# A change to a kernel

A Trainium2 kernel in raw Bass. Each change is traced through the code before it is run; then its result is given, and at the end why.

## The inputs

From the reference program:

~~~python
D_MODEL = 2048
BATCH = 1
SEQ = 256
DEPTH = 1
N_DIFF_HEADS = 8
DIFF_QK_DIM = 64
DIFF_V_DIM = 2 * DIFF_QK_DIM
N_DSA_HEADS = 8
DSA_HEAD_DIM = 128
N_IDX_HEADS = 16
IDX_DIM = 64
INDEX_TOPK = 256
D_FF = ((8 * D_MODEL // 3 + 255) // 256) * 256
ROPE_THETA = 500000.0
ROPE_FRACTION = 4
Q_BLOCK = 128
ADA_CHUNKS = 6
RMS_EPS = 1e-6
DIFF_Q = N_DIFF_HEADS * 2 * DIFF_QK_DIM
DIFF_K = N_DIFF_HEADS * 2 * DIFF_QK_DIM
DIFF_V = N_DIFF_HEADS * DIFF_V_DIM
DSA_Q = N_DSA_HEADS * DSA_HEAD_DIM
DSA_K = DSA_HEAD_DIM
DSA_V = DSA_HEAD_DIM
IDX_Q = N_IDX_HEADS * IDX_DIM
IDX_K = IDX_DIM
IDX_W = N_IDX_HEADS
PROJ_SIZES = (DIFF_Q, DIFF_K, DIFF_V, DSA_Q, DSA_K, DSA_V, IDX_Q, IDX_K, IDX_W)
PROJ_TOTAL = sum(PROJ_SIZES)
MIX_WIDTH = DIFF_V + N_DSA_HEADS * DSA_HEAD_DIM
GRID_W = 64
N_META = 16
EPS = 1e-6
NEG_INF = -1e30
NA_HEADS = 8
NA_HEAD_DIM = 128
NA_WIN_ROWS = 8
NA_WIN_COLS = 16
NA_COL_BLOCK = 16
NA_KEY_COLS = NA_COL_BLOCK + NA_WIN_COLS
MLA_HEADS = 8
MLA_Q_RANK = 512
def setup_inputs(seed=0):
    out = dict(first_inputs(seed))
    for name, value in second_inputs(seed + 1).items():
        if name != "x":
            out[name + "_2"] = value
    return out
def setup_inputs(seed=0):
    import zlib
    import numpy as np
    out = dict(_drawn_inputs(seed))
    spreads = {}
    factors = {'g_ffn_post': 3.429,
     'lambda_q1': 8.0,
     'na_q_g_2': 3.783,
     'na_k_g_2': 3.006,
     'na_meta_bias_2': 11.905,
     'mla_cq_g_2': 4.405,
     'mla_q_g_2': 4.319,
     'mla_k_g_2': 4.763,
     'conv_b_2': 30.433,
     'na_rpb_2': 5.655,
     'na_out_g_2': 2.758,
     'mla_out_g_2': 2.79,
     'ffn_norm_g_2': 4.083}
    for name, (base, spread) in spreads.items():
        noise = np.random.default_rng([zlib.crc32(name.encode()), seed]).standard_normal(out[name].shape)
        drawn = base * np.exp(spread * noise) if base else spread * noise
        out[name] = __import__('jax').numpy.asarray(drawn.astype(out[name].dtype))
    for name, factor in factors.items():
        out[name] = (out[name] * factor).astype(out[name].dtype)
    return out
~~~

## The kernel

This version passes the check below. Parts that the changes do not touch are left out, as marked.

~~~python
from contextlib import ExitStack
import math
import numpy as np
import concourse.bass as bass
from concourse import mybir
from concourse.alu_op_type import AluOpType as ALU
F32 = mybir.dt.float32
F32R = mybir.dt.float32r
I32 = mybir.dt.int32
ACT = mybir.ActivationFunctionType
AX = mybir.AxisListType.X
P = 128
D = 2048
KT = D // P
S = 256
META = 16
N2 = S + META
# ... lines 18 to 80 left out
    first = np.clip(q - 8, 0, 48)
# ... lines 82 to 135 left out
    def __init__(self, at=0):
        self.at, self.i, self.per = at, None, 0
# ... lines 138 to 141 left out
        self.at, self.i = self.start + self.per * times, None
# ... lines 143 to 149 left out
        self.eng, self.sem, self.n = eng, sem, Count()
    def __call__(self, *links):
        for ins in links:
# ... lines 153 to 155 left out
def program(nc, a):
    with ExitStack() as ctx:
        def sem(name):
            return ctx.enter_context(nc.semaphore(name))
        cursor = [2208]
        def place(name, shape, dt=F32, at=None):
            size = 4 * int(np.prod(shape[1:]))
            if at is None:
                at, cursor[0] = cursor[0], (cursor[0] + size + 31) // 32 * 32
            return nc.alloc_sbuf_tensor_at(name, shape, dt, offset=at)
        def over(start, *parts):
            made = []
            for name, shape, *dt in parts:
                made.append(place(name, shape, dt[0] if dt else F32, at=start))
                start += (4 * int(np.prod(shape[1:])) + 31) // 32 * 32
# ... lines 171 to 174 left out
        x_res = place("x_res", [P, KT, N2])
        x_hi_at = cursor[0]
        x_hi = place("x_hi", [P, KT, N2], F32R)
        x_lo_at = cursor[0]
        x_lo = place("x_lo", [P, KT, N2], F32R)
        branch_f = place("branch_f", [P, KT, S], at=x_hi_at)
        xmeta = place("xmeta", [META, D], at=x_lo_at)
# ... lines 182 to 188 left out
        sq_at = cursor[0]
        sq = place("sq", [P, 2, N2])
        tmp_at = cursor[0]
# ... lines 192 to 197 stand in the diff
        lamv = place("lamv", [P, 8])
        rstd = place("rstd", [P, 4])
        newton = place("newton", [P, 2, 4])
        rstd_rows = place("rstd_rows", [P, N2])
        x_sum = place("x_sum", [P, 2])
        iwt = place("iwt", [P, 2, 16])
# ... lines 204 to 206 left out
        mbias = place("mbias", [P, 8, META + 1])
# ... lines 208 to 218 left out
        (turned_m, rows_m), _ = over(acc_at, ("turned_m", [META, 2, P]), ("rows_m", [P, 2, P]))
        turned_k = place("turned_k", [P, 2, 2, P], at=gpad_at)
        mrow_na = place("mrow_na", [P, 2, META], at=gain_at)
# ... lines 222 to 229 left out
        assert vtok_at + 8 * D <= end - 12288 - 4 * 8 * S
# ... lines 231 to 235 left out
        xtok = place("xtok", [P, 2, D], at=vtok_at)
# ... lines 237 to 242 left out
        (branch_a, branch_a_ssq), _ = over(arena, ("branch_a", [P, KT, S]),
                                           ("branch_a_ssq", [P, 2, S]))
        branch_f_ssq = place("branch_f_ssq", [P, 2, S], at=x_lo_at + 4 * D)
        res2_ssq = place("res2_ssq", [P, 2, NC], at=arena)
        (proj2, vtok2, sheets2, turned2, na_out, mla_out), end = over(
            arena, ("proj2", [P, 43, N2]), ("vtok2", [P, 3, 8, P]), ("sheets2", [P, 3, 2, N2]),
# ... lines 249 to 255 left out
        rq, rq_neg, rq_meta, rq_meta_neg = iwt[:, :, 0:8], iwt[:, :, 8:16], top8[:, 0:2], top8[:, 2:4]
# ... lines 257 to 281 left out
        cleared, packs_turned, vec_ready, csilu_ready = (sem("cleared"), sem("packs_turned"), sem("vec_ready"),
                                                         sem("csilu_ready"))
        x_turned, x_copied = sem("x_turned"), sem("x_copied")
# ... lines 285 to 289 left out
        n_presum = sem("norm_presummed")
        n_sq, n_col, n_rstd, n_bc, n_app, n_hi, n_lo = (sem("norm_" + s) for s in (
# ... lines 292 to 296 left out
                                               sem("selected"))
        h_inverse = sem("head_inverse")
        h_scored, h_masked, h_exp, h_normed, h_turned, h_copied, h_out, h_taken, h_low = (
            sem("head_" + s) for s in ("scored", "masked", "exp", "normed", "turned", "copied", "out", "taken", "low"))
# ... lines 301 to 306 stand in the diff
        rq_turned = sem("query_rstd_turned")
        rq_ready = sem("query_rstd_ready")
        conv_ready, silu_ready, hid_high, hid_low = (sem("conv_ready"), sem("silu_ready"), sem("hidden_high"),
# ... lines 310 to 315 left out
            return sum(k not in DVE_ADDS for k in range(t))
        SH_A, SC_A, GT_A, SH_F, SC_F, GT_F = (KT * j for j in range(6))
        def blocks(n):
# ... lines 319 to 328 stand in the diff
            at["presum"] += 1 + tiles - direct if presum is not None else 0
            at["norm"] += 1
            at["group"] += len(groups) if uses else 0
            at["use"] += len(uses)
            at["split"] += len(uses) if split else 0
        def g_col(v, rows=P):
            return vec[0:rows, v:v + 1]
        def one(rows=P):
            return cst[0:rows, C_ONE:C_ONE + 1]
        qn = lambda h: proj2[:, 2 * h, :]
        qr = lambda h: proj2[0:64, 2 * h + 1, :]
        kn = lambda h: proj2[:, 16 + h, :]
        vv = lambda h: proj2[:, T2_FREE + h, :]
        kr = lambda h: proj2[0:64, T2_FREE + h, :]
        kpe = proj2[0:64, T2_KPE, :]
        kpg = proj2[0:64, T2_CQ, :]
        norm("attn_pre", S, D, [[x_res[:, t, 0:S] for t in range(KT)]],
             [(0, x_res[:, t, 0:S], gain[:, 0, t:t + 1], x_hi[:, t, 0:S], x_lo[:, t, 0:S],
               mod[:, SH_A + t:SH_A + t + 1]) for t in range(KT)], True, given=x_sum)
        norm("diff", S, P, [[dout[:, h, :]] for h in range(8)],
             [(h, dout[:, h, :], lamv[:, 7:8], x_hi[:, h, 0:S], x_lo[:, h, 0:S], None) for h in range(8)], True)
        norm("attn_post", S, D, [[branch_a[:, t, :] for t in range(KT)]],
             [(0, branch_a[:, t, :], gain[:, 1, t:t + 1], branch_a[:, t, :]) for t in range(KT)], False,
             branch_a_ssq, direct=4)
        norm("ffn_pre", S, D, [[x_res[:, t, 0:S] for t in range(KT)]],
             [(0, x_res[:, t, 0:S], gain[:, 0, t:t + 1], x_hi[:, t, 0:S], x_lo[:, t, 0:S],
               mod[:, SH_F + t:SH_F + t + 1]) for t in range(KT)], True, column=True)
# ... lines 356 to 364 stand in the diff
                   proj2[:, first_tile + t, :]) for t in range(4)])
        latents = [proj2[:, T2_CQ + t, :] for t in range(6)]
        norm("latent", N2, 512, [latents[0:4], latents[4:6] * 2],
             [(t // 4, latents[t], g_col(V_CQG + t if t < 4 else V_CKVG + t - 4), latents[t]) for t in range(6)])
        norm("na_out", NC, 1024, [[na_out[:, t, :] for t in range(8)]],
             [(0, na_out[:, t, :], g_col(V_NAOUT + t), x_hi[:, t, 0:NC], x_lo[:, t, 0:NC], None)
              for t in range(8)], True, na_out_ssq, direct=1)
        norm("mla_q", N2, 192, [[qn(h), qr(h)] for h in range(8)], [])
        norm("mla_k", N2, 192, [[kn(h)] for h in range(8)],
             [u for h in range(8) for u in ((h, kn(h), g_col(V_MKN), kn(h)), (h, kpg, one(64), kr(h)))], shared=kpe)
        norm("mla_out", NC, 1024, [[mla_out[:, t, :] for t in range(8)]],
             [(0, mla_out[:, t, :], g_col(V_MLAOUT + t), x_hi[:, 8 + t, 0:NC], x_lo[:, 8 + t, 0:NC], None)
              for t in range(8)], True, mla_out_ssq, direct=1)
        norm("ffn2", NC, D, [[x_res[:, t, 0:NC] for t in range(KT)]],
             [(0, x_res[:, t, 0:NC], g_col(V_FFN + t), x_hi[:, t, 0:NC], x_lo[:, t, 0:NC], None)
              for t in range(KT)], True, res2_ssq, direct=4)
# ... lines 381 to 386 left out
        def square_ring(name):
            return sq if name == "diff" else sq_wide if norms[name]["n"] == N2 and name != "mix" else sq4
        def column_bank(b):
            return bank[(7, 6, 4)[b]]
# ... lines 391 to 398 left out
        def lane(name, g):
            return (g % 4, g // 4) if len(norms[name]["groups"]) == 8 else (g, 0)
        def lanes(name):
            return 32 * min(len(norms[name]["groups"]), 4)
        def sum_bank(name):
            return bank[5 if name == "diff" else 7]
        def spread_row(name, g, rows, n):
# ... lines 406 to 411 left out
            return bank[5 if len(norms[name]["groups"]) == 1 else 7 - g % 4][0:rows, 0:n]
        def norm_end(name, what):
            n = norms[name]
            return n["first"][what] + {"norm": 1, "group": len(n["groups"]), "use": len(n["uses"]),
                                       "split": len(n["uses"]), "col": 1 if n["presum"] is not None else
                                       sum(len(g) for g in n["groups"]) + (n["shared"] is not None)}[what]
        def pair(k):
            return rope1[:, k, :].unsqueeze(1).broadcast_to([P, 2, S])
# ... lines 420 to 434 left out
        def rope_at(buf, r, src):
            rows, width = src.shape[0], int(np.prod(src.shape[1:]))
# ... lines 437 to 465 left out
        def _(sp):
# ... lines 467 to 478 left out
            def loop(times, per, body):
                with sp.Fori(0, times) as i:
                    u.enter(i, per)
                    body(i)
                    u.leave(times)
# ... lines 484 to 488 left out
            def ada_of(part, n):
# ... lines 490 to 494 left out
                if v == 1:
                    sp.wait_ge(x_turned, KT // 2)
# ... lines 497 to 556 left out
            sp.dma_start(mbias[:, :, 1:META + 1], bias.unsqueeze(0).broadcast_to([P, 8, META])).then_inc(mb_in, 16)
# ... lines 558 to 586 left out
        def _(pool):
            for b in (packs, newton, rstd):
                pool.memset(b[:], 1.0).then_inc(cleared, 1)
# ... lines 590 to 597 left out
            def presum(name, src):
# ... lines 599 to 601 left out
                pool.tensor_tensor(both[:, 0, 0:n], both[:, 0, 0:n], both[:, 1, 0:n], ALU.add).then_inc(n_presum, 1)
# ... lines 603 to 640 left out
            pool.memset(rows_x[:, :], 0.0).then_inc(cleared, 1)
            pool.wait_ge(cleared, 4)
# ... lines 643 to 654 left out
            def add_branch(name, branch, first):
                for t in range(KT):
# ... lines 657 to 659 left out
                    pool.tensor_tensor(x_res[:, t, 0:S], x_res[:, t, 0:S], branch[:, t, :],
                                       ALU.add).then_inc(added, 1)
# ... lines 662 to 690 left out
            add_branch("ffn_post", branch_f, KT)
# ... lines 692 to 694 left out
            pool.memset(vtok2[:, 2, :, :], 0.0).then_inc(cleared, 1)
            pool.memset(turned2[:, :, 2 * S:3 * S], 0.0).then_inc(cleared, 1)
# ... lines 697 to 706 left out
            presum_heads("na_out", na_out, 16, 2)
            def key_ready():
                pool.wait_ge(kpe_ready, 1)
# ... lines 710 to 715 stand in the diff
            pool.wait_ge(r_sum, len(turns1) + 9)
            pool.wait_ge(r_sin, len(turns1) + 9)
            pool.wait_ge(r_cos, len(turns1) + 9)
            pool.memset(gpad[:, :, S + 1:S + 2], 0.0).then_inc(cleared, 1)
            pool.wait_ge(tile_done, 4 + 4 * BLOCKS_NA + 1)
            presum_start("ffn2")
            presum_blocks("ffn2", x_res, FREED_NA)
            hidden_lows(11)
        @block.scalar
        def _(act):
            d, su, t, ad, ur = Count(), Count(), Count(4), Count(), Count()
            def split(width=UK * COLS, skip=0, used=0, tiles=None):
# ... lines 728 to 734 left out
                act.activation(w_hi[ps][:, 0:width], raw[slot][:, 0:width], ACT.Copy).then_inc(hi_ready, 1)
# ... lines 736 to 739 left out
            def split_block(units, skip=0, width=UK * COLS, behind=UK * COLS, before=None):
                for j in range(1, units + 1):
                    if before:
                        before(j)
                    w = width if units < 12 or j < 8 else 3 * COLS
# ... lines 745 to 749 left out
            def loop(times, pers, body):
                pers = (pers[0], pers[0] - pers[0] // pers[4], *pers[1:4])
                counts = (d, su, t, ad, ur)
                with act.Fori(0, times) as i:
                    for c, per in zip(counts, pers):
                        c.enter(i, per)
                    body(i)
                    for c in counts:
                        c.leave(times)
            act.wait_ge(cleared, 1)
# ... lines 760 to 763 left out
            act.activation(csilu[:, :], vec[:, V_C:V_C + KT], ACT.Silu).then_inc(csilu_ready, 1)
            act.dma_start(pos_i[:, :], a["positions"][0:1, :].broadcast_to([P, S])).then_inc(pos_in, 16)
            for j, name in enumerate(("lambda_q1", "lambda_k1", "lambda_q2", "lambda_k2")):
                act.dma_start(lam_in[:, j, :], a[name][0:1, :].broadcast_to([P, 64])).then_inc(lam_in_s, 16)
            act.wait_ge(x_in, 16)
            for b in range(2):
                act.activation(w_hi[b][:, :], xtok[:, b, :], ACT.Square,
                               accum_out=x_sum[:, b:b + 1]).then_inc(x_summed, 1)
            for g in range(KT // 2):
                act.wait_ge(x_turned, g + 1)
                act.activation(x_res[:, 2 * g:2 * g + 2, 0:S], bank[g % 2][:, :].rearrange(
                    "p (t n) -> p t n", t=2), ACT.Copy).then_inc(x_copied, 1)
# ... lines 776 to 799 left out
                    act.activation(dst, dst, ACT.Sin).then_inc(rope_ready, 1)
            def square_into(name, j, src):
                n, ring = norms[name], square_ring(name)
                slots = ring.shape[1]
# ... lines 804 to 810 stand in the diff
                shared = [[n["shared"]]] if n["shared"] is not None else []
                for g, group in enumerate(n["groups"] + shared):
                    for k, src in enumerate(group):
                        if part is not None and g != part:
# ... lines 815 to 820 left out
            def highs(name, k0=0, k1=KT):
# ... lines 822 to 832 left out
            def scatter(r, rows, tiles, src, one=None):
                act.wait_ge(r_out, r + 1)
                for j in range(4):
                    for g in range(32 // rows):
                        if one not in (None, j * (32 // rows) + g):
# ... lines 838 to 840 left out
            def rope_rows(n):
# ... lines 842 to 844 left out
                if n == 3:
                    act.wait_ge(cleared, 4)
# ... lines 847 to 986 left out
            loop(2, (4, 4, 1, 8, 4), lambda i: out1(i + 1))
            out1(3, ssq="attn_post")
            def squares_of_sums(name, before):
                def after(t):
                    if t in DVE_ADDS:
                        act.wait_ge(added_dve, before * len(DVE_ADDS) + DVE_ADDS.index(t) + 1)
                    else:
                        act.wait_ge(added, before * (KT - len(DVE_ADDS)) + added_before(t) + 1)
# ... lines 995 to 1011 left out
            loop(4, (8, 8, 1, 12, 4), lambda i: mlp1(i + 1, with_ada=True))
            loop(6, (8, 8, 0, 8, 4), lambda i: mlp1(i + 5))
            act.wait_ge(tile_done, 4 + 4 * (BLOCKS_OUT1 + 22))
            act.dma_start(xmeta[0:1, :], a["meta_tokens_2"][META - 1:META, :]).then_inc(meta_in, 16)
            act.dma_start(xmeta[1:META, :], a["meta_tokens_2"][0:META - 1, :]).then_inc(meta_in, 16)
            def down1(i, ssq=None):
                split_block(12)
                for m in range(4):
                    take_branch(branch_f, i, m, ssq)
                t.at += 4
            down1(0)
            for g in range(KT // 8):
# ... lines 1024 to 1032 stand in the diff
                for r in range(2):
                    if q == 0:
                        row = mrow_na[:, r, :]
                        ins = act.activation(row, row, ACT.Exp, bias=mstat[:, r:r + 1], accum_out=mstat[:, 2 + r:3 + r])
# ... lines 1037 to 1040 left out
            def meta_turned(q):
# ... lines 1042 to 1044 left out
                act.activation(turned_m[:, :, :].rearrange("p r h -> p (r h)"), bank[7][0:META, 0:2 * P],
# ... lines 1046 to 1056 left out
            for i, j in enumerate(ORDER_IN2):
                for q in range(1, 5):
                    if i == 0:
                        highs("mix", 4 * q - 4, 4 * q)
# ... lines 1061 to 1067 left out
                if i == 7:
                    meta_exp(0, META)
                tail = in2_width(i) < COLS
                for m, rows in enumerate(TAIL2 if tail else FOUR):
                    take(m, lambda b: act.activation(proj2[0:rows, 4 * j + m, :], b[0:rows, 0:N2], ACT.Copy),
                         2 if tail and m == 2 else 1)
                t.at += 4
                if i == 0:
                    act.wait_ge(n_lo, norm_end("mix", "split"))
                    act.dma_start(tmp[0:64, 1, :], a["positions_2"][0:1, :].broadcast_to([64, N2])).then_inc(pos2_in, 16)
# ... lines 1078 to 1082 left out
            def take_queries(j):
                for m in range(4):
# ... lines 1085 to 1087 left out
                    act.activation(proj2[0:rows, 4 * j + m, :], bank[m][0:rows, 0:N2], ACT.Identity,
# ... lines 1089 to 1164 left out
        def _(dve):
# ... lines 1166 to 1174 left out
            def loop(times, pers, body):
                counts = (d, ur, chain.n)
                with dve.Fori(0, times) as i:
                    for c, per in zip(counts, pers):
                        c.enter(i, per)
                    body(i)
                    for c in counts:
                        c.leave(times)
# ... lines 1183 to 1206 left out
            dve.tensor_reduce(lamv[:, 0:2], prod, AX, ALU.add).then_inc(lam_summed, 1)
# ... lines 1208 to 1227 left out
            def statistics(name, half=None):
                n = norms[name]
                steps = {None: (0, 1, 2, 3), 0: (0, 1), 1: (2, 3)}[half] if half in (None, 0, 1) else half
                first, cols = n["first"], n["n"]
# ... lines 1232 to 1241 left out
                if 0 in steps:
                    if n["given"] is not None:
                        dve.wait_ge(x_summed, 2)
                        dve.wait_ge(cleared, 3)
# ... lines 1246 to 1268 left out
            def apply(name, k0=0, k1=None, add=False):
                n = norms[name]
                first, k1 = n["first"], len(n["uses"]) if k1 is None else k1
                def low(k):
# ... lines 1273 to 1277 left out
                    else:
                        dve.scalar_tensor_tensor(lo, t, shift, hi, ALU.add, ALU.subtract).then_inc(n_lo, 1)
                seen = -1
                for k, use in list(enumerate(n["uses"]))[k0:k1]:
# ... lines 1282 to 1291 left out
                    if add and k - 1 in DVE_ADDS:
                        dve.wait_ge(n_app, first["use"] + k)
                        dve.tensor_tensor(x_res[:, k - 1, 0:S], x_res[:, k - 1, 0:S], n["uses"][k - 1][1],
                                          ALU.add).then_inc(added_dve, 1)
# ... lines 1296 to 1324 left out
            def add_rows(r):
# ... lines 1326 to 1328 left out
                dve.tensor_tensor(src, turned_at(r, src), rope_at(rope_c, r, src), ALU.add).then_inc(r_out, 1)
            modulate_quarter(0)
            dve.wait_ge(x_copied, 8)
# ... lines 1332 to 1334 left out
            for u in range(44):
# ... lines 1336 to 1345 left out
                if part:
                    tail = in1_width(n) < COLS
                    for m, rows in enumerate(TAIL1 if tail else FOUR):
                        t_ = proj[0:rows, 4 * ORDER_IN1[n] + m, :]
                        dve.wait_ge(tile_done, 4 + 4 * u + m + 1)
                        dve.tensor_tensor(t_, t_, in1_bank(u, m)[0:rows, 0:S], ALU.add).then_inc(
# ... lines 1352 to 1402 left out
            def mask(g):
                s, what, h = g % 2, kind(g), g % 8
                dve.wait_ge(h_scored, g + 1)
# ... lines 1406 to 1463 left out
            def heads(g0, g1, lead=None):
                meta, keys = g0 // 8 - 2, META if g0 == 16 else N2
# ... lines 1466 to 1498 left out
            loop(3, (4, 8, 12), lambda i: out1(i + 1))
            modulation(32, 80, 20)
            chain(dve.tensor_tensor(gain[:, 1, :], mod[:, GT_A:GT_A + KT], vec[:, V_GAPOST:V_GAPOST + KT], ALU.mult))
            chain(dve.scalar_tensor_tensor(gain[:, 0, :], mod[:, SC_F:SC_F + KT], 1.0, vec[:, V_GFPRE:V_GFPRE + KT],
                                           ALU.add, ALU.mult))
            statistics("attn_post")
            dve.wait_ge(bank_freed, 4 + 4 * BLOCKS_OUT1)
            apply("attn_post", add=True)
# ... lines 1507 to 1518 left out
            mlp1(0, quarters("ffn_pre"))
            loop(4, (8, 12, 12), lambda i: mlp1(i + 1, ada_block=i + ADA_MLP1))
            loop(6, (8, 8, 0), lambda i: mlp1(i + 5))
# ... lines 1522 to 1528 stand in the diff
            dve.wait_ge(bank_freed, 4 + 4 * (FREED_IN2 - 8))
            apply("ffn_post", add=True)
            statistics("mix")
            def bias_tiles(j0):
                for j in (j0, j0 + 1):
                    dve.wait_ge(bias_turned, j + 1)
                    dst = bias_na[:, :, :, :].rearrange("p h r c -> p (h r) c")[:, 8 * j:8 * j + 8, :]
                    dve.tensor_tensor(dst, bank[4 + j % 2][:, :].rearrange("p (r c) -> p r c", r=8),
                                      cst[:, C_COL:C_COL + 64].unsqueeze(1).broadcast_to([P, 8, 64]),
                                      ALU.add).then_inc(bias_ready, 1)
            def meta_mask(q, n):
                dve.wait_ge(m_scored, q + 1)
                if q == 0:
                    both = bank[4][:, 0:2 * META].rearrange("p (r k) -> p r k", r=2)
                    chain(*[dve.scalar_tensor_tensor(mrow_na[32 * j:32 * j + 32, :, :], both[32 * j:32 * j + 32], NA_SCALE,
                                                     mbias[32 * j:32 * j + 32, j:8:4, 0:META], ALU.mult, ALU.add)
                            for j in range(4)])
                    chain(dve.tensor_reduce(mstat[:, 4:6], mrow_na[:, :, :], AX, ALU.max))
                    dve.tensor_scalar(mstat[:, 0:2], mstat[:, 4:6], -1.0, None, ALU.mult).then_inc(m_masked, 1)
                    return
                chain(*[dve.tensor_reduce(mstat[:, 4 + r:5 + r], bank[7 - r][:, 0:n], AX, ALU.max) for r in range(2)])
# ... lines 1550 to 1558 left out
            def values2(first, j0):
                dve.wait_ge(cleared, 6)
                take_values(first, 4, 2, lambda j: vtok2[:, 0:2, j0 + j, :], lambda j: vtok2[0:META, 2, j0 + j, :])
            for i in range(8):
                if i == 2:
                    dve.wait_ge(cleared, 6)
                for q in range(1, 5):
                    if i == 0:
                        apply("mix", 4 * q - 4, 4 * q)
# ... lines 1568 to 1578 left out
                    elif i == 7 and q == 1:
                        dve.wait_ge(mb_in, 16)
                        chain(dve.tensor_copy(mbias[:, :, 0], mbias[:, :, META]))
                    elif i == 7 and q == 2:
                        apply("latent")
                    elif i == 7 and q == 3:
                        meta_mask(0, META)
# ... lines 1586 to 1591 left out
            def rope_add(r):
# ... lines 1593 to 1595 left out
                dve.tensor_tensor(src, turned_at(r, src), rope_at(rope_c2, r, src), ALU.add).then_inc(r_out, 1)
# ... lines 1597 to 1651 left out
            def onto_residual(i, m, first, b):
                dve.wait_ge(tile_done, 4 + first + i * 4 + m + 1)
                t_ = (x_res[:, 4 * i + m, 0:b] if isinstance(i, int) else
                      x_res[:, bass.ds(i * 4 + m, 1), 0:b].rearrange("p a n -> p (a n)"))
                dve.tensor_tensor(t_, t_, bank[m][:, 0:b], ALU.add).then_inc(bank_freed, 1)
# ... lines 1657 to 1669 left out
            heads(24, 32, lambda: meta_mask(1, N2))
            statistics("mla_out")
            out2(0, BLOCKS_NA, quarters("mla_out", 2))
# ... lines 1673 to 1679 stand in the diff
                        before(q)
                    rest()
                for k, v in enumerate((V_CW0, V_CW1, V_CW2, V_CONVB)):
                    ins = dve.tensor_copy(conv[:, k, :], vec[:, bass.ds(i * 4 + (v if k < 3 else V_CONVB), 4)])
                chain(ins)
                for m in range(4):
# ... lines 1686 to 1690 left out
                    chain(dve.tensor_scalar(t_, gpad[:, m, 0:S], conv[:, 0, m:m + 1], conv[:, 3, m:m + 1], ALU.mult,
                                            ALU.add))
                    chain(dve.scalar_tensor_tensor(t_, gpad[:, m, 1:S + 1], conv[:, 1, m:m + 1], t_, ALU.mult,
                                                   ALU.add))
                    ins = dve.scalar_tensor_tensor(t_, gpad[:, m, 2:S + 2], conv[:, 2, m:m + 1], t_, ALU.mult,
                                                   ALU.add)
# ... lines 1697 to 1703 left out
            loop(10, (8, 8, 9), lambda i: mlp2(i + 1))
# ... lines 1705 to 1709 left out
            loop(3, (12, 12, 0), down2)
# ... lines 1711 to 1715 left out
        def _(pe):
            d, t, up, ur = Count(), Count(), Count(), Count()
            def loop(times, pers, body):
                with pe.Fori(0, times) as i:
                    for c, per in zip((d, t, ur, up), (*pers, 0)[0:4]):
                        c.enter(i, per)
                    body(i)
                    for c in (d, t, ur, up):
                        c.leave(times)
            def dense(units, rows, hi, lo, n, cols=None, width=COLS, step=1, last_unit=True, base=0, ready=None,
                      bank7=None, tile_ready=None, bank_ready=None, banks=None, lag=4):
                cols = cols or [P * m for m in range(len(rows))]
                for j, (k0, nk) in enumerate(units):
# ... lines 1729 to 1732 left out
                    wh, wl_ = (w[ps][:, 0:nk * width].rearrange("p (k c) -> p k c", k=nk) for w in (w_hi, w_lo))
# ... lines 1734 to 1747 left out
                                pe.wait_ge(n_lo, norms[tile_ready]["first"]["split"] + 4 * j + k + 1)
# ... lines 1749 to 1767 left out
            pe.wait_ge(cleared, 1)
            pe.transpose(bank[6][:, 0:P], packs[:, 0, :], ident).then_inc(packs_turned, 1)
            def ada_quarter(s, q):
# ... lines 1771 to 1778 left out
                for k in range(4):
                    ins = pe.matmul(ada_bank(s)[32 * k:32 * k + 32, :],
                                    csilu[:, 4 * q + k:4 * q + k + 1].broadcast_to([P, 32]),
# ... lines 1782 to 1798 left out
            for g in range(KT // 2):
                if g >= 2:
                    pe.wait_ge(x_copied, g - 1)
# ... lines 1802 to 1811 left out
            def ada_sum(b, out=bank[4]):
                pe.wait_ge(raw_free[(ur.at - 1) % RAW], ur.value(3, RAW))
                pe.wait_ge(ada_copied, b)
                for j in range(4):
                    ins = pe.matmul(out[:, j:j + 1], ada_acc[:, P * j:P * j + P], one(), start=True, stop=True)
# ... lines 1817 to 1824 stand in the diff
                        return ins
                    direct = n["direct"] if n["presum"] is not None else len(n["groups"][0])
                    if n["presum"] is not None:
                        pe.wait_ge(n_presum, first["presum"] + 1 + len(n["groups"][0]) - direct)
                        columns(n["presum"][:, 0, :], True, False)
                    else:
                        pe.wait_ge(n_rstd, first["norm"])
                    for k in range(direct):
                        pe.wait_ge(n_sq, first["sq"] + k + 1)
# ... lines 1834 to 1836 left out
                else:
                    j = first["sq"]
                    ring = square_ring(name)
                    if name in ("mla_q", "mla_k"):
                        pe.wait_ge(n_rstd, first["norm"])
# ... lines 1842 to 1845 left out
                    for g, group in enumerate(n["groups"]):
                        for src in group:
# ... lines 1848 to 1850 left out
                            pe.wait_ge(n_sq, j + 1)
                            i = j - first["sq"]
                            rows, (at_, r) = src.shape[0], lane(name, g)
                            pick = (cst[0:rows, C_PICK + 1 - r:C_PICK + 33 - r] if groups == 8 else
                                    one(rows).broadcast_to([rows, 32]))
                            of_lane = [k for k, (g_, _) in enumerate((g_, s_) for g_, gr in enumerate(n["groups"])
                                                                     for s_ in gr) if lane(name, g_)[0] == at_]
                            pe.matmul(sum_bank(name)[32 * at_:32 * at_ + 32, 0:cols], pick,
                                      ring[0:rows, i % ring.shape[1], 0:cols], start=i == of_lane[0],
                                      stop=i == of_lane[-1] and n["shared"] is None).then_inc(n_col, 1)
                            j += 1
                    if n["shared"] is not None:
                        pe.wait_ge(n_sq, j + 1)
                        rows = n["shared"].shape[0]
                        for at_ in range(4):
                            ins = pe.matmul(sum_bank(name)[32 * at_:32 * at_ + 32, 0:cols],
                                            one(rows).broadcast_to([rows, 32]),
                                            ring[0:rows, (j - first["sq"]) % ring.shape[1], 0:cols], start=False,
                                            stop=True)
                        ins.then_inc(n_col, 1)
            def spread(name, g0=0, g1=None):
                n = norms[name]
                first, cols, width, groups = n["first"], n["n"], blocks(n["n"]), len(n["groups"])
                used = [u[0] for u in n["uses"]]
                pe.wait_ge(n_rstd, first["norm"] + 1)
                for g in range(g0, groups if g1 is None else g1):
                    if g >= 4 and name != "diff":
                        pe.wait_ge(n_app, first["use"] + len([u for u in used if u <= g - 4]))
                    if n["column"]:
                        for b, (b0, bn) in enumerate(width):
                            ins = pe.matmul(spread_row(name, None if name == "attn_pre" else 0, P, cols)[:, b0:b0 + bn], rstd[0:bn, b:b + 1].broadcast_to([bn, P]),
# ... lines 1882 to 1964 left out
            def turn_values(first, tiles, meta, beside=None):
                for j, src in enumerate(tiles):
# ... lines 1967 to 1970 left out
                    if meta:
                        pe.transpose(b[0:META, 2 * P:3 * P], src[:, S:N2], ident)
# ... lines 1973 to 2006 left out
            def scores(g):
# ... lines 2008 to 2022 left out
                else:
                    for m in range(2):
                        b, c = bank[4 * s + m][:, 0:N2], slice(P * m, P * m + P)
                        if what == "na":
# ... lines 2027 to 2033 stand in the diff
                pe.wait_ge(h_normed, g + 1)
                if g >= 2:
                    pe.wait_ge(h_copied, g - 1)
# ... lines 2037 to 2044 left out
                else:
                    for m in range(2):
# ... lines 2047 to 2049 left out
                        ins = pe.transpose(b3[0:META, P * m:P * m + P], sh[:, S:N2], ident)
# ... lines 2051 to 2072 left out
            def meta_turn(q, n):
# ... lines 2074 to 2078 left out
                for r in range(2):
                    ins = pe.transpose(bank[7][0:META, P * r:P * r + P], row[:, r, n - META:n], ident)
                ins.then_inc(m_turned, 1)
            def meta_out(q):
                pe.wait_ge(m_copied, q + 1)
                first = 0 if q else 2
                for r in range(2):
                    for k in range(first, 3):
                        for j in range(4):
                            c, h = slice(32 * j, 32 * j + 32), 4 * r + j
                            stay = turned_m[:, r, c] if k == 2 else turned_k[:, r, k, c]
                            ins = pe.matmul(bank[7][c, 2 * P + P * r:3 * P + P * r], stay,
                                            vtok2[0:META if k == 2 else P, k, h, :], start=k == first, stop=k == 2)
# ... lines 2092 to 2145 left out
            loop(3, (4, 4, 8), lambda i: out1(i + 1))
# ... lines 2147 to 2155 left out
            loop(4, (8, 4, 12, 4), lambda i: mlp1(i + 1, ada_block=i + ADA_MLP1))
            loop(6, (8, 4, 8, 4), lambda i: mlp1(i + 5))
# ... lines 2158 to 2166 left out
            for g in range(KT // 8):
                for j in range(8):
                    c = P * (8 * g + j)
                    ins = pe.transpose(bank[5 + g % 2][:, META * j:META * j + META], xmeta[:, c:c + P],
                                       ident[0:META, 0:META])
                ins.then_inc(x_turned, 1)
            loop(3, (12, 4, 12), down)
            pe.wait_ge(x_copied, 10)
            sums("ffn_post")
            sums("mix")
            V2 = [proj2[:, T2_V + h, :] for h in range(8)]
            def meta_scores(q, n):
                pe.wait_ge(n_app, norm_end("mla_k" if q else "na_k1", "use"))
                for r in range(2):
                    out = bank[7 - r][:, 0:n] if q else bank[4][:, n * r:n * r + n]
                    for j in range(4):
                        h = 4 * r + j
                        query, key = (qn(h), kn(h)) if q else (proj2[:, T2_Q + h, :], proj2[:, T2_K + h, N2 - n:N2])
                        ins = pe.matmul(out[32 * j:32 * j + 32, :], query[:, S:S + 1].broadcast_to([P, 32]), key,
# ... lines 2186 to 2193 stand in the diff
                    if q == 1:
                        pe.wait_ge(bias_in, 16 * 16)
                    for j in (2 * q - 2, 2 * q - 1):
# ... lines 2197 to 2212 left out
                elif i == 7 and q == 2:
                    meta_scores(0, META)
# ... lines 2215 to 2218 left out
            for i in range(8):
                dense(K16, TAIL2 if in2_width(i) < COLS else FOUR, *xs(N2), N2, width=in2_width(i),
                      ready=lambda q: in2_beside(i, q), tile_ready="mix" if i == 0 else None)
            pe.wait_ge(bank_freed, 4 + 4 * FREED_IN2)
            pe.wait_ge(m_masked, 1)
            pe.wait_ge(cleared, 6)
# ... lines 2225 to 2237 left out
            for j in range(4):
                dense([(8, 4)], [P, 64, P, 64], *xs(N2), N2, cols=[0, P, 192, 192 + P], width=384)
# ... lines 2240 to 2250 left out
            for j in range(4):
                dense([(0, 2)], FOUR, *kv, N2, cols=[512 * (j % 2) + P * m for m in range(4)], width=1024,
# ... lines 2253 to 2256 left out
            VV = [vv(h) for h in range(8)]
            def out2_beside(i, q):
# ... lines 2259 to 2263 left out
                if i == 0 and q == 1:
                    pe.wait_ge(bank_freed, 4 + 4 * FREED_UP)
                    pe.wait_ge(n_app, norm_end("na_out", "use"))
                    pe.wait_ge(n_rstd, norms["mla_q"]["first"]["norm"] + 1)
# ... lines 2268 to 2270 left out
                elif i == 1:
# ... lines 2272 to 2275 left out
                    for h in range(8):
                        c = slice(32 * (h % 4), 32 * (h % 4) + 32)
                        at_ = 32 * (h % 4) + h // 4
                        ins = pe.matmul(bank[6][c, S + h // 4:S + 1 + h // 4], ident[c, at_:at_ + 1].broadcast_to([32, 32]),
# ... lines 2280 to 2283 left out
                    pe.wait_ge(r_out, R2 + 9)
                    spread("mla_k", 4 * q, 4 * q + 4)
            for i in range(4):
# ... lines 2287 to 2292 stand in the diff
            dense(K16[2:4], FOUR, *xs(NC), NC, tile_ready="mla_out")
            for i in range(1, 4):
                dense(K16[2:4], FOUR, *xs(NC), NC)
# ... lines 2296 to 2300 left out
            loop(10, (8, 4, 8, 4), lambda i: mlp2(i + 1))
            down(0, ready=hidden_ready(FT))
            loop(3, (12, 4, 12), down)
            pe.wait_ge(bank_freed, 4 + 4 * FREED_ALL)
            for q in range(8):
                if q >= 2:
                    pe.wait_ge(y_copied, q - 1)
                for j in range(4):
                    ins = pe.transpose(bank[4 + q % 2][:, P * j:P * j + P],
                                       x_res[:, 4 * (q % 4) + j, P * (q // 4):P * (q // 4) + P], ident)
# ... lines 2311 to 2316 left out
def kernel(**inputs):
# ... lines 2318 to 2323 left out
    for name, x in given.items():
        arrays["in_" + name] = x
        args[name] = nc.dram_tensor("in_" + name, x.shape, mybir.dt.from_np(x.dtype), kind="ExternalInput").ap()
    args["out"] = nc.dram_tensor("out_x", (1, S, D), F32, kind="ExternalOutput").ap()
# ... lines 2328 to 2330 left out
~~~

## The check

Each version is built for the chip and then run in the instruction-level simulator with its race detector on. The run must end, and the outputs must be finite and agree with the reference within bounds. A version can fail by a data race, a semaphore race, a deadlock, NaN or inf, wrong values, a read of memory that it has not written, or a refusal by the build. The simulator fills memory that was never written with NaN and refuses most reads of bytes that still belong to an earlier tile. The race detector takes semaphore waits and drains, with what follows from them, as order. Queue order serves between TensorE's matmuls and transposes, except in the row-tile case below; on another engine it does not order a compute instruction's write after an earlier compute instruction's read, whatever the distance. It also counts as data races, when nothing orders them, two engines on one PSUM bank and 32-partition quadrant, reads included; two matmuls from different row tiles of one tiling mode into one bank and quadrant; and two Pool instructions in which different Q7 cores both read or both write the same 16 partitions, the cores being counted from each operand's start partition. A wait on an engine's compute instruction covers its earlier compute instructions. Most reads of SBUF or PSUM bytes last written under another tensor's name are refused, padding included.

## Change 1, to the kernel above

~~~diff
--- before.py
+++ after.py
@@ -192,6 +192,7 @@
         tmp = place("tmp", [P, 2, N2])
         assert tmp_at == sq_at + 4 * 2 * N2
         sq4 = place("sq4", [P, 4, N2], at=sq_at)
+        meta_sq = place("meta_sq", [P, KT, META], at=sq_at)
         csilu = place("csilu", [P, KT])
         gain_at = cursor[0]
         gain = place("gain", [P, 2, KT])
@@ -301,6 +302,7 @@
         m_scored, m_masked, m_exp, m_normed, m_turned, m_copied, m_out, m_rows, m_back, m_taken = (
             sem("meta_" + s) for s in ("scored", "masked", "exp", "inverse", "turned", "copied", "out", "rows", "back",
                                        "taken"))
+        meta_squared, meta_reduced = sem("meta_tokens_squared"), sem("meta_tokens_reduced")
         added = sem("added")
         added_dve = sem("added_by_vector")
         lat_high, lat_low = sem("latent_high"), sem("latent_low")
@@ -319,10 +321,10 @@
             return [(b, min(P, n - b)) for b in range(0, n, P)]
         norms, at = {}, dict(sq=0, col=0, presum=0, norm=0, group=0, use=0, split=0)
         def norm(name, n, dim, groups, uses, split=False, presum=None, given=None, shared=None, direct=0,
-                 column=False):
+                 column=False, own=None):
             norms[name] = dict(n=n, dim=dim, groups=groups, uses=uses, split=split, presum=presum, given=given,
                                shared=shared, direct=direct, column=column or presum is not None or given is not None,
-                               first=dict(at))
+                               own=own or n, first=dict(at))
             tiles = 0 if given is not None else sum(len(g) for g in groups) + (shared is not None)
             at["sq"] += direct if presum is not None else tiles
             at["col"] += 1 if presum is not None else tiles
@@ -356,9 +358,9 @@
         norm("ffn_post", S, D, [[branch_f[:, t, :] for t in range(KT)]],
              [(0, branch_f[:, t, :], gain[:, 1, t:t + 1], branch_f[:, t, :]) for t in range(KT)], False,
              branch_f_ssq, direct=4)
-        norm("mix", N2, D, [[x_res[:, t, :] for t in range(KT)]],
+        norm("mix", N2, D, [[x_res[:, t, 0:S] for t in range(KT)]],
              [(0, x_res[:, t, :], g_col(V_MIX + t), x_hi[:, t, :], x_lo[:, t, :], None) for t in range(KT)], True,
-             column=True)
+             column=True, own=S)
         for part, first_tile in (("na_q0", 0), ("na_q1", 4), ("na_k0", 8), ("na_k1", 12)):
             norm(part, N2, P, [[proj2[:, first_tile + t, :]] for t in range(4)],
                  [(t, proj2[:, first_tile + t, :], g_col(V_NAQ if first_tile < 8 else V_NAK),
@@ -710,6 +712,9 @@
                 pool.wait_ge(rope_ready, 6)
             rotate_cos("key", key_ready)
             rotate_cos("query", lambda: pool.wait_ge(bank_freed, 4 + 4 * (FREED_IN2 + 4)))
+            pool.wait_ge(h_scored, 24)
+            pool.memset(proj2[64:P, 1:16:2, :], 0.0).then_inc(cleared, 1)
+            pool.wait_ge(cleared, 7)
             pool.wait_ge(tile_done, 4 + 4 * BLOCKS_UP)
             pool.wait_ge(n_col, norm_end("na_out", "col"))
             presum_heads("mla_out", mla_out, 24, 4)
@@ -804,7 +809,7 @@
                 read = n["first"]["col"] + max(j - slots + 1, 0)
                 if read:
                     act.wait_ge(n_col, read)
-                act.activation(ring[0:src.shape[0], j % slots, 0:n["n"]], src, ACT.Square).then_inc(n_sq, 1)
+                act.activation(ring[0:src.shape[0], j % slots, 0:n["own"]], src, ACT.Square).then_inc(n_sq, 1)
             def squares(name, after=None, part=None):
                 n = norms[name]
                 j = n["first"]["sq"]
@@ -1024,9 +1029,11 @@
                 act.wait_ge(x_turned, 8 + g + 1)
                 act.activation(x_res[:, 8 * g:8 * g + 8, S:N2], bank[5 + g % 2][:, 0:8 * META].rearrange(
                     "p (t n) -> p t n", t=8), ACT.Copy).then_inc(x_copied, 1)
+            act.wait_ge(x_copied, 10)
+            act.activation(meta_sq[:, :, :], x_res[:, :, S:N2], ACT.Square).then_inc(meta_squared, 1)
             loop(2, (12, 4, 0, 12, 12), lambda i: down1(i + 1))
+            act.wait_ge(meta_reduced, 1)
             down1(3, ssq="ffn_post")
-            act.wait_ge(x_copied, 10)
             squares_of_sums("mix", 1)
             def meta_exp(q, n):
                 act.wait_ge(m_masked, q + 1)
@@ -1522,7 +1529,11 @@
             def down1(i):
                 for j in range(1, 13):
                     rest(3 * COLS if 8 <= j < 12 else UK * COLS)
-            loop(4, (12, 12, 0), down1)
+            down1(0)
+            dve.wait_ge(meta_squared, 1)
+            dve.tensor_reduce(iwt[:, 0, :], meta_sq[:, :, :].rearrange("p t n -> p n t"), AX, ALU.add).then_inc(
+                meta_reduced, 1)
+            loop(3, (12, 12, 0), lambda i: down1(i + 1))
             modulation(80, 96, 24)
             chain(dve.tensor_tensor(gain[:, 1, :], mod[:, GT_F:GT_F + KT], vec[:, V_GFPOST:V_GFPOST + KT], ALU.mult))
             statistics("ffn_post")
@@ -1673,7 +1684,7 @@
             for i in range(1, 4):
                 out2(i, BLOCKS_NA)
             statistics("ffn2")
-            dve.wait_ge(cleared, 7)
+            dve.wait_ge(cleared, 8)
             def mlp2(i, before=None):
                 for q in range(4):
                     if before:
@@ -1817,8 +1828,11 @@
                 ins.then_inc(ada_cols, 1)
             def collect(name, part=None):
                 n = norms[name]
-                first, cols, width, groups = n["first"], n["n"], blocks(n["n"]), len(n["groups"])
+                first, cols, width, groups = n["first"], n["n"], blocks(n["own"]), len(n["groups"])
                 if n["column"]:
+                    if n["own"] < cols:
+                        pe.wait_ge(meta_reduced, 1)
+                        pe.matmul(column_bank(2)[0:META, 0:1], iwt[:, 0, :], one(), start=True, stop=True)
                     def columns(x, start, stop):
                         for b, (b0, bn) in enumerate(width):
                             ins = pe.matmul(column_bank(b)[0:bn, 0:1], x[:, b0:b0 + bn], one(), start=start, stop=stop)
@@ -2027,7 +2041,7 @@
                             ins = pe.matmul(b, proj2[:, T2_Q + h, c], proj2[:, T2_K + h, :], start=True, stop=True)
                         else:
                             pe.matmul(b, qn(h)[:, c], kn(h), start=True, stop=False)
-                            ins = pe.matmul(b, qr(h)[:, c], kr(h), start=False, stop=True)
+                            ins = pe.matmul(b, proj2[:, 2 * h + 1, c], vv(h), start=False, stop=True)
                 ins.then_inc(h_scored, 1)
             def turn(g):
                 s = g % 2
@@ -2186,8 +2200,9 @@
                                         start=True, stop=not q)
                     for j in range(4 if q else 0):
                         h = 4 * r + j
-                        ins = pe.matmul(out[32 * j:32 * j + 32, :], qr(h)[:, S:S + 1].broadcast_to([64, 32]), kr(h),
-                                        start=False, stop=True)
+                        ins = pe.matmul(out[32 * j:32 * j + 32, :],
+                                        proj2[:, 2 * h + 1, S:S + 1].broadcast_to([P, 32]), vv(h), start=False,
+                                        stop=True)
                 ins.then_inc(m_scored, 1)
             def in2_beside(i, q):
                 if i == 1 and q:
@@ -2287,6 +2302,7 @@
                 dense(K16[0:2], FOUR, *xs(NC), NC, ready=lambda q: out2_beside(i, q))
             pe.wait_ge(n_app, norm_end("mla_k", "use"))
             pe.wait_ge(bank_freed, 4 + 4 * FREED_NA)
+            pe.wait_ge(cleared, 7)
             heads(24, 32, lambda: meta_scores(1, N2))
             pe.wait_ge(h_taken, 32)
             sums("mla_out")
~~~

### Trace

1. The hunks in order.
   - `meta_sq` [P,16,16] F32 is placed at `sq_at`, over `sq`/`sq4`.
   - Semaphores `meta_squared` and `meta_reduced` are added.
   - `norm` gains `own`, default `n`. `mix` gets groups of width S and `own=S`.
   - Pool: wait `h_scored` 24, memset `proj2[64:P, 1:16:2, :]` with `cleared` +1, wait `cleared` 7.
   - ACT: `square_into` writes width `own`. After the meta copies come a Square into `meta_sq` and, before `down1(3)`, a wait on `meta_reduced`. The `x_copied` wait moves earlier.
   - DVE: `down1(0)` is peeled, and a reduction into `iwt[:, 0, :]` is added. The final `cleared` wait goes from 7 to 8.
   - PE: `collect` uses `blocks(own)` and adds one matmul into bank 4. The MLA second score matmuls, main and meta, take 128 rows. A `cleared` 7 wait precedes heads 24 to 31.

2. Is `meta_sq` inside storage that is free? It is 16*16*4 = 1024 bytes per partition, inside slot 0 of `sq4` (272*4 = 1088 bytes). The last printed norm before it is `ffn_pre`. Its column sums had to reach DVE's statistics and the mlp blocks before ACT's `act.wait_ge(tile_done, 4 + 4 * (BLOCKS_OUT1 + 22))`, so PE's reads of the ring are done. The next ring users are the four direct squares of `ffn_post` in `down1(3, ssq="ffn_post")`, since `down1(0..2)` pass `ssq=None`. `act.wait_ge(meta_reduced, 1)` stands directly before that call, so the write after DVE's read is ordered. The body of `take_branch` is left out.

3. Will a later ring read meet bytes last written as `meta_sq`? Slot 0 is rewritten as `sq4` over 0:256, which is 1024 bytes, exactly the extent of `meta_sq`. `collect` for `mix` reads blocks (0,128) and (128,128), none past 256. Later wide squares write their full width before PE reads it.

4. Meta squares. ACT waits `x_copied` 10: 8 increments from the first turn and 2 from g = 0, 1. The Square then reads `x_res[:, :, S:N2]`, 16 by 16 elements. DVE waits `meta_squared` 1 and reduces the view `p n t` over t into [P,16], so column n holds the sum over 16 tiles for meta token n. Could those columns change before `mix`? `add_branch` and DVE's `added_dve` adds both touch only `0:S`, so the squares stay valid.

5. Does peeling DVE's loop break counts? `down1` has 12 `rest` calls, and the per-trip counts are (12, 12, 0). Before: trips 0 to 3 in one Fori. After: 12 advanced in plain Python, then three trips of 12, for 48 in both. The reduction stands outside the loop and increments `meta_reduced`, and `down1` makes no chain call, so the chain period of 0 holds. ACT and PE already peel block 0.

6. Is there a cycle? PE does `down(0)`, the meta transposes, then its loop. ACT copies both groups, squares, and enters its loop. DVE finishes `down1(0)` and waits for that square. PE's transposes need only work up to block 0, and ACT's square needs only those transposes. ACT's wait for DVE comes after ACT's blocks 1 and 2. DVE is past the reduction before its own block 1, so nothing waits backward.

7. `iwt`. Its earlier use belongs to the first part's index weights, and its later one is `rq`. DVE writes columns 0:16 of row 0, and PE reads them as `iwt[:, 0, :]` behind `pe.wait_ge(meta_reduced, 1)`. The rewrite as `rq` belongs to the MLA queries, long after `mix` statistics, which need PE's column sums.

8. The added matmul. Output is `column_bank(2)[0:META, 0:1]`, bank 4; stationary is [128,16], moving [128,1], both fp32 in SBUF. It is issued before `pe.wait_ge(n_rstd, first["norm"])`, so could ACT still read bank 4 from `ada_sum`? `sums("ffn_post")` precedes it. Its `spread` holds `pe.wait_ge(n_rstd, first["norm"] + 1)`, and DVE runs `modulation(80, 96, 24)` before `statistics("ffn_post")`. That value equals `mix`'s own `first["norm"]`, so the early issue loses no order. Bank 5 carries the row spread, banks 7 and 6 the other columns, and the down blocks use 0 to 3.

9. Does DVE's read of bank 4 wait for that matmul? It has no increment, but the later `n_col` increments are on the same queue, and the Trainium skill's TensorE page says matmuls complete in program order. `start=True, stop=True` clears only bank 4's bits. `statistics` and `spread` still use `n["n"]` = 272, so three blocks are consumed and all three are written: 128, 128 and 16 rows. The `at` counts are unchanged at 16 tiles.

10. Zeroed query halves. `qr(h)` is tile 2h+1, rows 0:64, and `1:16:2` gives tiles 1, 3, ..., 15, all eight. Width is all 272 columns, so the meta query column S is included. Query evacuation writes rows `[P,64,P,64]`, never 64:128 of an odd tile, so it neither undoes nor races with the memset. The old contents are NA queries and keys. Their readers are `meta_scores(0)` and scores 16 to 23 on PE, and `pool.wait_ge(h_scored, 24)` covers all eight.

11. Key halves. `vv(h)` is `proj2[:, T2_FREE + h, :]`, the same tile as `kr(h)` but 128 rows. Rows 0:64 are overwritten by the `mla_k` uses. Rows 64:128 keep the MLA values, finite and written as `proj2`. Product with zero adds exactly 0, so scores are those of K=64. Are the rows written before head 24? The key norm writes into the same tiles after their values, and PE holds `n_app` at `norm_end("mla_k", "use")`. The meta form uses the same pair at column S. K=128 on both sides is legal.

12. `cleared`. Increments: three, then `rows_x` 4, `vtok2` 5, `turned2` 6, the new memset 7, `gpad` 8. DVE's old wait for `gpad` was 7 and is now 8. PE's new wait 7 precedes heads 24. The printed waits at 6 are unaffected. All increments come from Pool, and Pool itself waits 7 before going on to `gpad`.

13. The memset starts at partition 64, so by the check's counting cores 0 to 3 write 64:127, while a full-height Pool op uses cores 4 to 7 there. Behind it, `pool.wait_ge(cleared, 7)` orders everything. In front of it, the nearest work is the query cosine product on 64-row sources, partitions 0:63, with no common group of 16. Further back is `presum_heads("na_out", ...)`, full height. `h_scored` 24 does not cover it, since it follows the heads' outputs. Between them lie `kpe_ready` and `bank_freed` at `FREED_IN2 + 4`. Whether these imply `n_presum` depends on PE lines left out, where `na_out` is collected. This stays open and gives no certain fault.

14. Could Pool's new wait stall others? Scores 24 onward need `cleared` 7, and Pool needs only `h_scored` 24. The query rotation before it already needs query banks freed, later than those scores. No cycle appears.

15. Weighing. Values, counts, banks and the overlay close. The riskiest new access is PE's 128-row read of `proj2[:, 2 * h + 1, c]`, closed by `pe.wait_ge(cleared, 7)`. The remaining doubt is the partition-64 memset against earlier full-height Pool work, a possible data race only. The forecast is a pass.

Verdict before the run: it passes the check (chance of passing: 75 in 100).

### Result

The version passed the check. It also gave the right result on a Trainium2 chip.

## Why change 1 passed

A near version failed with a data race:

~~~text
RaceCondition: Serialization hazard (Pool instruction with Q7 core 0 writing SBUF partitions 64-79 then Pool instruction with Q7 core 4 writing SBUF partitions 64-79): the earlier instruction is Pool instruction #288 and engine Pool is only synchronized with Pool instructions through #285 when the current instruction issues; two Q7 cores both reading, or both writing, the same 16 SBUF partitions at the same time can corrupt data and hang the Pool engine (seen on trn2 hardware). Make the Pool engine wait for the earlier instruction's completion before it issues the current one.
Earlier instruction:
[cut]
~~~

From that version to this one:

~~~diff
--- before.py
+++ after.py
@@ -715,4 +715,5 @@
             pool.wait_ge(h_scored, 24)
             pool.memset(proj2[64:P, 1:16:2, :], 0.0).then_inc(cleared, 1)
+            pool.wait_ge(cleared, 7)
             pool.wait_ge(tile_done, 4 + 4 * BLOCKS_UP)
             pool.wait_ge(n_col, norm_end("na_out", "col"))
~~~

The easiest place to break was the new `pool.memset(proj2[64:P, 1:16:2, :], 0.0).then_inc(cleared, 1)`. Its operand starts at partition 64, so Q7 core 0 writes 64-79. A Pool operand starting at 0 gives those partitions to core 4. The deciding rule comes from the check and the message: two Pool instructions in which different cores both write the same 16 partitions need a completion wait or an explicit drain. The Trainium skill's GPSIMD page agrees that consecutive Pool instructions are no barrier between cores.

The memset adds the seventh `cleared` increment, and `pool.wait_ge(cleared, 7)` waits for it before `presum_heads("mla_out", mla_out, 24, 4)`. The near version lacks only that line. Its message names core 0 on 64-79, then core 4 on 64-79, with the earlier instruction #288 and Pool synchronized only through #285. #288 is likely the memset, and the later one likely a full-height operation of the pre-summing. The cut message does not name them. The waits `tile_done` and `n_col` stood there too and did not cover the memset.

PE's 128-row reads are held separately by `pe.wait_ge(cleared, 7)`. A version without that wait was not run.

The trace in hindsight. The forecast was right. Step 13 decided it: it counted cores from partition 64 and closed the following side with `pool.wait_ge(cleared, 7)`. Step 15 ranked PE's read as riskiest, while the near run failed on Pool's own next work. 

Step 13's view of the work before the memset rested on left-out rotation lines. Step 14's claim that query banks are freed "later than those scores" rested on left-out constants. Steps 2, 7 and 8 also lean partly on left-out bodies. The checker's pass settles step 13's open doubt for the checker in this version. The right result on the chip does not prove that order there.

To carry over. When a Pool instruction is added whose operand starts at a partition other than 0, count Q7 cores from that start and compare with the Pool instructions on both sides. Where different cores write the same 16 partitions, find a Pool wait from which the earlier one's completion follows, or an explicit Pool drain, since a wait on PE alone does not hold Pool.
